# A change to a kernel

A Trainium2 kernel in raw Bass. Each change is traced through the code before it is run; then its result is given, and at the end why.

## The inputs

From the reference program:

~~~python
D_MODEL = 1024
BATCH = 1
SEQ = 2048
DEPTH = 2
N_MIXERS = 2
N_GLA = (DEPTH + 1) // 2
N_POOL = DEPTH // 2
GLA_HEADS = 4
GLA_KD = D_MODEL // 2
GLA_VD = D_MODEL
GLA_DK = GLA_KD // GLA_HEADS
GLA_DV = GLA_VD // GLA_HEADS
GLA_GATE_RANK = 16
GLA_GATE_NORMALIZER = 16.0
GLA_CHUNK = 64
GLA_IN = 2 * GLA_KD + 2 * GLA_VD + GLA_GATE_RANK
POOL_EXPAND = 2
POOL_WIDTH = POOL_EXPAND * D_MODEL
POOL_WINDOWS = (2, 4, 8, 16)
POOL_GROUPS = len(POOL_WINDOWS)
POOL_GW = POOL_WIDTH // POOL_GROUPS
DEEPNORM_ALPHA = (2.0 * DEPTH) ** 0.25
DEEPNORM_BETA = (8.0 * DEPTH) ** -0.25
LN_EPS = 1e-5
RMS_EPS = 1e-6
kernel_name = "gla_pool_interleaved_deepnorm"
_drawn_inputs = setup_inputs
def setup_inputs(seed: int = 0) -> dict:
    key = jax.random.key(seed)
    ks = jax.random.split(key, 16)
    f32 = jnp.float32
    nrm = lambda k, s, sc: (jax.random.normal(k, s, f32) * sc)
    return {
        "x": jax.random.normal(ks[0], (BATCH, SEQ, D_MODEL), f32),
        "gla_w_in": nrm(ks[1], (N_GLA, D_MODEL, GLA_IN), D_MODEL ** -0.5),
        "gla_w_gk": nrm(ks[2], (N_GLA, GLA_GATE_RANK, GLA_KD), GLA_GATE_RANK ** -0.5),
        "gla_b_gk": nrm(ks[3], (N_GLA, GLA_KD), 0.02),
        "gla_norm_w": 1.0 + nrm(ks[4], (N_GLA, GLA_DV), 0.02),
        "gla_w_out": nrm(ks[5], (N_GLA, GLA_VD, D_MODEL), GLA_VD ** -0.5 * DEEPNORM_BETA),
        "pool_w_in": nrm(ks[6], (N_POOL, D_MODEL, 2 * POOL_WIDTH), D_MODEL ** -0.5),
        "pool_w_grp": nrm(ks[7], (N_POOL, POOL_GROUPS, POOL_GW, POOL_GW), POOL_GW ** -0.5),
        "pool_b_grp": nrm(ks[8], (N_POOL, POOL_GROUPS, POOL_GW), 0.02),
        "pool_scale": 1.0 + nrm(ks[9], (N_POOL, POOL_WIDTH), 0.02),
        "pool_w_out": nrm(ks[10], (N_POOL, POOL_WIDTH, D_MODEL), POOL_WIDTH ** -0.5 * DEEPNORM_BETA),
        "ln_g": 1.0 + nrm(ks[11], (DEPTH, D_MODEL), 0.02),
        "ln_b": nrm(ks[12], (DEPTH, D_MODEL), 0.02),
    }
def setup_inputs(seed=0):
    import zlib
    import numpy as np
    out = dict(_drawn_inputs(seed))
    spreads = {}
    factors = {'gla_b_gk': 8.0, 'gla_norm_w': 8.0, 'pool_b_grp': 8.0, 'pool_scale': 8.0}
    for name, (base, spread) in spreads.items():
        noise = np.random.default_rng([zlib.crc32(name.encode()), seed]).standard_normal(out[name].shape)
        drawn = base * np.exp(spread * noise) if base else spread * noise
        out[name] = __import__('jax').numpy.asarray(drawn.astype(out[name].dtype))
    for name, factor in factors.items():
        out[name] = (out[name] * factor).astype(out[name].dtype)
    return out
~~~

## The kernel

This version passes the check below. Parts that the changes do not touch are left out, as marked.

~~~python
import concourse.bass as bass
from concourse import mybir
from contextlib import ExitStack
F32 = mybir.dt.float32
F32R = mybir.dt.float32r
I32 = mybir.dt.int32
ALU = mybir.AluOpType
ACT = mybir.ActivationFunctionType
ds = bass.ds
P = 128
SEQ = 2048
D = 1024
KT = D // P
HEADS = 4
DK = 128
# ... lines 16 to 20 left out
BLK = 512
NB = SEQ // BLK
KD = HEADS * DK
VD = HEADS * DV
POOL_W = 2048
WINDOWS = (2, 4, 8, 16)
GROUPS = len(WINDOWS)
GW = POOL_W // GROUPS
GT = GW // P
MT = POOL_W // P
PAD = max(WINDOWS)
ALPHA = 4.0 ** 0.25
LN_EPS = 1e-5
RMS_EPS = 1e-6
# ... lines 35 to 40 stand in the diff
    ROWS = 2
    QKV_LOADS = 4
    def __init__(self, nc, ctx, a):
        self.nc, self.at, self.a = nc, SBUF_START, a
        sems = lambda name, n: [ctx.enter_context(nc.semaphore(f"{name}{i}")) for i in range(n)]
        self.ps = ctx.enter_context(nc.psum_tensor("banks", [P, 8, BLK], F32))
        scratch = lambda name, shape: nc.dram_tensor(name, shape, F32).ap()
        self.w_fused = scratch("w_fused", [MT, P, KT, P])
        self.x_in = scratch("x_in", [2, 8, P, KT // 2, BLK])
        self.q_tiles, self.k2_tiles, self.kn_tiles = (
            scratch(n, [NT, P, KD]) for n in ("q_tiles", "k2_tiles", "kn_tiles"))
# ... lines 52 to 57 left out
        self.ident = self.place("ident", [P, P])
        self.correct = self.place("correct", [P, GROUPS, PAD])
# ... lines 60 to 75 left out
        self.out_hi_at, self.at = self.at, self.at + KT * D * 4
        self.out_lo_at = self.at
        self.out_raw = self.place("a_w_raw", [P, KT, D])
        self.out_loaded, self.ln_loaded = sems("out_loaded", KT // 2), sems("ln_loaded", 1)[0]
        self.at = self.ln_at
        self.b_hi, self.b_lo, self.b_raw = {}, {}, {}
        for j in ORDER:
# ... lines 83 to 86 left out
            self.b_raw[j] = self.place(f"b_raw{j}", [P, HALF_K, BLK])
        self.q, self.k2, self.kn, self.v = ({} for _ in range(4))
        self.qkv0_at = self.at
        self.place_qkv(0)
        self.qkv0_end, self.at = self.at, self.qkv0_at
        self.in_raw0 = self.place("in_raw0", [P, 2 * KT, P])
        self.in_end = self.at
        self.at = self.in_end + 2 * KT * P * 4
        self.sums = [self.place(f"h_s{n}", [P, HALF_K, P]) for n in range(1, 5)]
        self.in_loaded = sems("in_loaded", 2)
        self.x_in_stored = sems("x_in_stored", 2)
        self.q_stored, self.k_stored, self.kn_stored = (sems(n, 1)[0] for n in ("q_stored", "k_stored", "kn_stored"))
        self.head_at = self.in_end + 2 * KT * P * 4 + 4 * HALF_K * P * 4
# ... lines 100 to 105 stand in the diff
        self.mixed_stored = sems("mixed_stored", 1)[0]
        self.rows_at = SBUF_END - 4 * D * 4
        self.at = self.rows_at
        self.rows = [self.place(f"rows{s}", [P, D]) for s in range(self.ROWS)]
        self.rows_loaded = sems("rows_loaded", self.ROWS)
        self.at = self.rows_at + 2 * D * 4
# ... lines 112 to 115 left out
        self.at = self.mix_raw_at
        self.pair_raw0 = self.place("pair_raw0", [P, 2 * KT, P])
        self.pair_loaded = sems("pair_loaded", 2)
    def place(self, name, shape, dtype=F32):
        size = 4
        for n in shape[1:]:
            size *= n
        t = self.nc.alloc_sbuf_tensor_at(name, shape, dtype, offset=self.at)
        self.at += (size + 31) // 32 * 32
        return t
# ... lines 126 to 133 left out
    def load_x_pair(self, sp, raw, i):
        for b in range(2):
            sp.dma_start(raw[:, b * KT:(b + 1) * KT, :].rearrange("p (q k) t -> p q (k t)", q=2),
                         self.x_in[i // HALF_K, 2 * b:2 * b + 2, :, i % HALF_K, :].rearrange("q p n -> p q n")
                         ).then_inc(self.in_loaded[i % 2], DMA)
# ... lines 139 to 143 left out
    def load_values(self, sp, t, s):
        sp.dma_start(self.v[s][:], self.v_tiles[ds(t, 1), :, :].rearrange("o p c -> (o p) c")
                     ).then_inc(self.qkv_loaded[s], DMA)
    def load_qkv(self, sp, t, s):
        self.load_qk(sp, t, s)
        self.load_values(sp, t, s)
    def load_pair(self, sp, raw, m, s):
        z_src = self.a["pool_w_in"][0].rearrange("(k p) c -> p k c", p=P)
        sp.dma_start(raw[:, 0:KT, :], self.w_fused[m]).then_inc(self.pair_loaded[s], DMA)
# ... lines 153 to 162 left out
    nc.tensor.matmul(out, a_hi, b_lo, start=False, stop=False, skip_group_check=True)
    return nc.tensor.matmul(out, a_lo, b_hi, start=False, stop=last, skip_group_check=True)
# ... lines 165 to 174 stand in the diff
    assert p.at == p.in_end + 2 * KT * P * 4
    w_grp = p.place("p_grp", [P, GT, GW])
# ... lines 177 to 184 stand in the diff
    with ExitStack():
        held = []
        def sem(name):
            held.append(nc.alloc_semaphore("p_" + name))
            return held[-1]
        in_loaded = [sem(f"in_loaded{s}") for s in range(IN)]
        rows_loaded = [sem(f"rows_loaded{s}") for s in range(ROWS)]
        stored = p.fused_stored
        grp_loaded = [sem(f"grp_loaded{c}") for c in range(GT)]
        b_loaded = {j: sem(f"b_loaded{j}") for j in V_LOADS}
        (g_hi, g_lo, turned, hi, lo, multiplied, copied, x_turned, x_copied, pool_done, ones_in, w_summed,
         b_summed, b_hi_done) = (
            sem(n) for n in ("g_hi", "g_lo", "turned", "hi", "lo", "multiplied", "copied", "x_turned", "x_copied",
                             "pool_done", "ones_in", "w_summed", "b_summed", "b_hi_done"))
        src_in = a["pool_w_in"][0].rearrange("(k p) c -> k p c", p=P)
        v_src = a["gla_w_in"][0].rearrange("(k p) c -> p k c", p=P)
        src_grp = a["pool_w_grp"][0].rearrange("g (k p) c -> p g k c", p=P)
        turned_ps = [p.ps[:, s, :] for s in range(2)]
        out_ps = [p.ps[:, 2 + s, :] for s in range(2)]
        x_ps = [p.ps[:, 4 + 2 * s:6 + 2 * s, :].rearrange("p b (k t) -> p (b k) t", t=P) for s in range(2)]
        TILES = GROUPS * KT
        SPLIT_AT = 2
        def x_tile(n):
            return n // 4 if n % 4 == 1 else None
        def part(n):
            o, first = (n - FIRST_PART) // 2, (n - FIRST_PART) % 2 * 2
            return tuple(V_PARTS)[o], slice(first, first + 2)
        def constants(dve):
# ... lines 213 to 217 left out
            dve.wait_ge(ones_in, 2)
            nc.vector.memset(p.keep[:].rearrange("p (c s) -> p c s", s=CHUNK)[:, :, 0:1], 0.0)
# ... lines 220 to 225 stand in the diff
                def load_in(n):
                    if n >= IN:
                        sp.wait_ge(turned, n - IN + 1)
                    sp.dma_start(w_in[n % IN][:], src_in[n % KT, :, n // KT * GW:(n // KT + 1) * GW]
                                 ).then_inc(in_loaded[n % IN], DMA)
# ... lines 231 to 235 left out
                def store_x(t):
                    sp.wait_ge(x_copied, t + 1)
                    half, c, b = t // KT, t % KT // 2, t % 2
# ... lines 239 to 247 stand in the diff
                        sp.wait_ge(p.x_in_stored[s], DMA)
                    p.load_x_pair(sp, p.in_raw0, 0)
                def load_grp(g):
                    for c in range(GT):
                        if g:
                            sp.wait_ge(g_lo, (g - 1) * GT + c + 1)
# ... lines 254 to 261 stand in the diff
                    load_in(n)
                load_x(0)
                for n in range(TILES):
                    if n + IN - 1 < TILES:
                        load_in(n + IN - 1)
                    if x_tile(n) is not None and x_tile(n) + 1 < KT:
                        load_x(x_tile(n) + 1)
                    if n >= 2:
# ... lines 270 to 284 stand in the diff
                pool.wait_ge(pool_done, 1)
                nc.gpsimd.affine_select(out=p.ident[:], in_=p.ident[:], compare_op=ALU.not_equal, fill=1.0,
# ... lines 287 to 290 left out
                                        base=0, pattern=[[0, HEADS], [1, P]], channel_multiplier=-1
                                        )
# ... lines 293 to 309 stand in the diff
                s1, s2, s3, s4 = p.sums
                a11, a12, a21, a22 = (r[:, q * HALF_K:(q + 1) * HALF_K, :] for q in range(4))
                pool.wait_ge(g_lo, GROUPS * GT)
                pool.wait_ge(p.in_loaded[0], 2 * DMA)
                nc.gpsimd.tensor_tensor(s1[:], a21, a22, ALU.add).then_inc(w_summed, 1)
                nc.gpsimd.tensor_tensor(s3[:], a11, a21, ALU.subtract).then_inc(w_summed, 1)
                pool.wait_ge(w_summed, 1)
                nc.gpsimd.tensor_tensor(s2[:], s1[:], a11, ALU.subtract).then_inc(w_summed, 1)
                pool.wait_ge(w_summed, 3)
                nc.gpsimd.tensor_tensor(s4[:], a12, s2[:], ALU.subtract)
            @block.tensor
            def _(pe):
                def turn(n):
                    pe.wait_ge(in_loaded[n % IN], (n // IN + 1) * DMA)
                    if n >= 2:
                        pe.wait_ge(lo, n - 1)
                    for c in range(GT):
                        last = nc.tensor.transpose(turned_ps[n % 2][:, c * P:(c + 1) * P],
                                                   w_in[n % IN][:, c * P:(c + 1) * P], p.ident[:])
                    last.then_inc(turned, 1)
                def turn_x(t):
                    pe.wait_ge(rows_loaded[t % ROWS], (t // ROWS + 1) * DMA)
                    if t >= 2:
                        pe.wait_ge(x_copied, t - 1)
                    for k in range(KT):
# ... lines 335 to 344 stand in the diff
                    g = n // KT
                    pe.wait_ge(lo, n + 1)
                    if n >= 2:
                        pe.wait_ge(copied, n - 1)
# ... lines 349 to 354 stand in the diff
            @block.scalar
            def _(act):
                def copy_out(n):
                    act.wait_ge(multiplied, n + 1)
                    if n >= 2:
                        act.wait_ge(stored[n % 2], n // 2 * DMA)
                    nc.scalar.activation(out[n % 2][:], out_ps[n % 2], ACT.Copy).then_inc(copied, 1)
                def grp_part(g, c):
                    act.wait_ge(grp_loaded[c], (g + 1) * DMA)
                    if g >= 2:
                        act.wait_ge(multiplied, (g - 1) * KT)
                    nc.scalar.activation(grp_hi[g % 2][:, c, :], w_grp[:, c, :], ACT.Copy).then_inc(g_hi, 1)
                for n in range(TILES):
                    act.wait_ge(turned, n + 1)
                    if n >= 2:
                        act.wait_ge(multiplied, n - 1)
                    nc.scalar.activation(t_hi[n % 2][:].rearrange("p c d -> p (c d)"), turned_ps[n % 2],
                                         ACT.Copy).then_inc(hi, 1)
                    if n >= OUT_LAG:
                        copy_out(n - OUT_LAG)
                    if n == 0:
                        for c in range(GT):
                            grp_part(0, c)
                    elif 0 <= n % KT - SPLIT_AT < GT and n // KT + 1 < GROUPS:
                        grp_part(n // KT + 1, n % KT - SPLIT_AT)
                    if x_tile(n) is not None:
# ... lines 381 to 384 left out
                        nc.scalar.activation(x_out[t % 2][:], x_ps[t % 2], ACT.Copy).then_inc(x_copied, 1)
                    if n >= FIRST_PART:
# ... lines 387 to 394 stand in the diff
                    dve.wait_ge(g_hi, g * GT + c + 1)
                    nc.vector.tensor_tensor(grp_lo[g % 2][:, c, :], w_grp[:, c, :], grp_hi[g % 2][:, c, :].bitcast(F32),
                                            ALU.subtract).then_inc(g_lo, 1)
                for n in range(TILES):
                    dve.wait_ge(hi, n + 1)
                    nc.vector.tensor_tensor(t_lo[n % 2][:].rearrange("p c d -> p (c d)"), turned_ps[n % 2],
                                            t_hi[n % 2][:].rearrange("p c d -> p (c d)").bitcast(F32),
                                            ALU.subtract).then_inc(lo, 1)
# ... lines 403 to 411 stand in the diff
                        nc.vector.tensor_tensor(p.b_lo[j][:, rows, :], p.b_raw[j][:, rows, :],
                                                p.b_hi[j][:, rows, :].bitcast(F32), ALU.subtract)
# ... lines 414 to 420 stand in the diff
    UNITS = (("g", 0), ("g", 1), ("qk", 0), ("qk", 1), ("g", 2), ("qk", 2), ("qk", 3), ("g", 3))
    STEP_OF = {unit: r for r, unit in enumerate(UNITS)}
    HALF = SEQ // 2
    HALF_CHUNKS = HALF // CHUNK
    POS = {j: n for n, j in enumerate(ORDER)}
# ... lines 426 to 445 left out
    x_hi, x_lo, x_raw = p.b_hi, p.b_lo, p.b_raw
    p.at = p.in_end
    raws = [p.in_raw0, p.place("h_raw1", [P, 2 * KT, P])]
    s1, s2, s3, s4 = p.sums
    p.at = p.head_at
    e_q, e_k, sums = (p.place(f"h_{n}", [P, HALF]) for n in ("e_q", "e_k", "sums"))
    rank = p.place("h_rank", [RANK_ROWS, HALF], F32R)
    alt_at = p.at
# ... lines 454 to 467 stand in the diff
    w_gk_raw = p.place("h_w_gk_raw", [RANK_ROWS, P])
# ... lines 469 to 471 left out
    p.at = p.head_at
    rank_w = p.place("h_rank_w", [P, KT, RANK_ROWS], F32R)
    p.at = p.head_at
# ... lines 475 to 477 left out
    p.at = alt_at
    terms = p.place("h_terms", [P, 4, BLK])
    p.at = g_at
    rows = p.place("h_rows", [P, D])
    x_out = p.place("h_x_out", [P, KT, P])
    p.at = p.qkv_end
# ... lines 484 to 488 left out
    def sem(name):
        held.append(nc.alloc_semaphore("h_" + name))
        return held[-1]
    pair_loaded, g_stored = p.in_loaded, p.g_stored
    q_stored, k_stored, kn_stored = p.q_stored, p.k_stored, p.kn_stored
# ... lines 494 to 505 stand in the diff
            "silu", "normed"))
# ... lines 507 to 560 left out
    with nc.Block() as block:
        @block.sync
        def _(sp):
# ... lines 564 to 570 left out
            def load_x(e, n):
                sp.wait_ge(product_mm, 7 * (e * EPOCH - 1) + n + 1)
# ... lines 573 to 595 left out
            def store_v(i, b):
                if b:
                    sp.wait_ge(u3_added, i + 1)
                    sp.wait_ge(c21_copied, i + 1)
                else:
                    sp.wait_ge(c11_copied, i + 1)
                    sp.wait_ge(c12_added, i + 1)
                sp.dma_start(p.v_tiles[p.x_tile(2 * i + b)], v_out[i % 2][:, b, :]).then_inc(v_stored[i % 2], DMA)
            def store(scratch, m, col, n, src, stored):
                first = (m // HEADS * 2 + n) * HALF_K
                sp.dma_start(scratch[first:first + HALF_K, :, col * P:(col + 1) * P].rearrange("t p c -> p t c"),
                             src.rearrange("p (t c) -> p t c", c=P)).then_inc(stored, DMA)
            def store_gates(m):
                for j in range(2):
                    sp.wait_ge(normed, 2 * m + j + 1)
                    for n in range(2):
                        store(p.g_tiles, m, m % HEADS * 2 + j, n, gates(m)[:, 2 * j + n, :],
                              g_stored[ALT if m % HEADS == 0 else MAIN])
            def store_q(m):
                for n in range(2):
                    sp.wait_ge(q_done, 2 * m + n + 1)
                    store(p.q_tiles, m, m % HEADS, n, e_q[:, n * BLK:(n + 1) * BLK], q_stored)
            def store_k(m, n):
                sp.wait_ge(k_done[n], m + 1)
                store(p.k2_tiles, m, m % HEADS, n, k2_of(m)[:, n, :], k_stored)
            def store_kn(m):
                for n in range(2):
                    sp.wait_ge(kn_copied, 2 * m + n + 1)
                    store(p.kn_tiles, m, m % HEADS, n, kn_of(m)[:, n, :], kn_stored)
            def load_columns():
                with nc.allow_non_contiguous_dma(reason="small parameter vectors as columns"):
                    for dst, src in ((p.b_gk, a["gla_b_gk"][0].rearrange("(h d) -> d h", d=P)),
                                     (p.norm_w, a["gla_norm_w"][0].rearrange("(j d) -> d j", d=P)),
                                     (p.b_grp, a["pool_b_grp"][0].rearrange("g (m d) -> d (g m)", d=P)),
# ... lines 630 to 635 stand in the diff
            load_gk(0)
            with nc.allow_non_contiguous_dma(reason="16 columns of the gates' first factor"):
                sp.dma_start(rank_raw[:], w_src[:, :, 2 * KD + 2 * VD:2 * KD + 2 * VD + GATE_RANK]
                             ).then_inc(rank_loaded, DMA)
            for i in range(STEPS):
                e = i // EPOCH + 1
                for n in range(-1, PRODUCTS - 1):
# ... lines 643 to 650 left out
                    if n == 0 and i + 2 < STEPS:
                        sp.wait_ge(w_lo_done, parts_to(i, PRODUCTS - 1))
                        sp.wait_ge(w_hi_done, PRODUCTS * (i + 1))
                        if i:
                            sp.wait_ge(w_summed, 4 * i)
# ... lines 656 to 687 left out
                    if i == STEPS - 1 and n == 0:
                        sp.wait_ge(w_lo_done, parts_to(i, PRODUCTS - 1))
                        sp.wait_ge(w_summed, 4 * i)
                        for stored, each in ((q_stored, 2), (k_stored, 2), (kn_stored, 2)):
                            sp.wait_ge(stored, LAST * each * DMA)
                        for s in range(2):
                            sp.wait_ge(v_stored[s], V_STEPS * DMA)
                            sp.wait_ge(p.fused_stored[s], GROUPS * KT // 2 * DMA)
# ... lines 696 to 698 left out
                    if i == STEPS - 1 and n >= 1:
                        sp.wait_ge(product_mm, PRODUCTS * i + n + 1)
# ... lines 701 to 705 left out
        def _(pe):
            def free(i, j):
                o = i - 2
                if j == 1 and o >= 0:
                    if kind(o) == "v":
                        pe.wait_ge(c11_copied, o + 1)
# ... lines 712 to 717 left out
                elif j in (6, 2):
                    pe.wait_ge(seeded, i + 1)
                elif j == 7:
                    pe.wait_ge(u2_copied, i + 1)
                elif j == 3:
                    pe.wait_ge(p5_copied, i + 1)
                elif j == 4:
                    pe.wait_ge(u3_added, i + 1)
            def product(i, n):
                j = ORDER[n]
                e = i // EPOCH
                if native(i, n):
                    pe.wait_ge(w_hi_done, PRODUCTS * i + n + 1)
                    pe.wait_ge(x_loaded[n], e * DMA)
                else:
                    pe.wait_ge(w_lo_done, parts_to(i, n))
                    if e and i % EPOCH == 0 or native(i - 1, n):
                        pe.wait_ge(x_lo_done, turns_to(e, n))
# ... lines 736 to 746 left out
                last.then_inc(product_mm, 1)
            def rank_rows(i):
                half = i // EPOCH - 1
                pe.wait_ge(rank_lo, 3 * (half + 1))
                pe.wait_ge(x_lo_done, turns_to(half + 1, POS[2]))
                if half:
                    pe.wait_ge(kn_copied, 2 * HEADS * half)
                for n, parts in enumerate((((1, 0), (2, HALF_K)), ((1, 0), (5, 0), (3, HALF_K)))):
                    count = 0
                    for j, first in parts:
                        if j in (5, 3):
                            pe.wait_ge(x_lo_done, turns_to(half + 1, POS[j]))
# ... lines 759 to 800 left out
        def _(act):
            def hi_part(i, n):
                if i >= STEPS:
                    return
                act.wait_ge(*weights_ready(i, ORDER[n]))
                if i:
                    act.wait_ge(product_mm, PRODUCTS * (i - 1) + n + 1)
                parts = w_raw if native(i, n) else w_hi
                nc.scalar.activation(parts[ORDER[n]][:], weights(i, ORDER[n]), ACT.Copy).then_inc(w_hi_done, 1)
            def turn_hi(e, n):
                j = ORDER[n]
                act.wait_ge(x_loaded[n], e * DMA)
                act.wait_ge(product_mm, PRODUCTS * (e * EPOCH - 1) + n + 1)
                nc.scalar.activation(x_hi[j][:], x_raw[j][:], ACT.Copy).then_inc(x_hi_done, 1)
# ... lines 815 to 824 left out
            def seed(i):
                o = i - 2
                act.wait_ge(product_mm, PRODUCTS * i + 1)
                if o >= 0:
                    if kind(o) == "v":
                        act.wait_ge(c21_copied, o + 1)
# ... lines 831 to 834 left out
                nc.scalar.activation(bank(i, 6), bank(i, 1), ACT.Copy).then_inc(seeded, 1)
            def copy_u2(i):
                act.wait_ge(product_mm, PRODUCTS * i + POS[6] + 1)
                if kind(i) == "v":
                    if i >= 2:
                        act.wait_ge(v_stored[i % 2], i // 2 * 2 * DMA)
                    elif i == 0:
                        for s in range(2):
                            act.wait_ge(p.fused_stored[s], GROUPS * KT // 2 * DMA)
# ... lines 844 to 853 left out
                nc.scalar.activation(dst, bank(i, 6), ACT.Copy).then_inc(u2_copied, 1)
            def copy_p5(i):
                act.wait_ge(product_mm, PRODUCTS * i + POS[5] + 1)
# ... lines 857 to 869 left out
                nc.scalar.activation(dst, bank(i, 5), ACT.Copy).then_inc(p5_copied, 1)
            def copy_c11(i):
                act.wait_ge(product_mm, PRODUCTS * i + POS[2] + 1)
                nc.scalar.activation(v_out[i % 2][:, 0, N1], bank(i, 2), ACT.Copy).then_inc(c11_copied, 1)
            def copy_c21(i):
                act.wait_ge(product_mm, PRODUCTS * i + POS[4] + 1)
                nc.scalar.activation(v_out[i % 2][:, 1, N1], bank(i, 4), ACT.Copy).then_inc(c21_copied, 1)
            def copy_x(u):
# ... lines 878 to 880 left out
                nc.scalar.activation(x_out[:].rearrange("p k t -> p (k t)"), gk_ps, ACT.Copy).then_inc(x_copied, 1)
# ... lines 882 to 898 left out
            def gk_part(m):
                act.wait_ge(gk_loaded, (m + 1) * (RANK_ROWS // GATE_RANK) * DMA)
                act.wait_ge(gk_mm, 2 * m)
                nc.scalar.activation(w_gk[:], w_gk_raw[:], ACT.Copy).then_inc(gk_hi, 1)
            def log_abs(m):
# ... lines 904 to 906 left out
                act.wait_ge(columns, 4 * DMA)
# ... lines 908 to 913 left out
            def exps(m):
                h, first = m % HEADS, m // HEADS * HALF_CHUNKS
                act.wait_ge(chain, CHAINED * (m + 1))
                nc.scalar.activation(e_q[:], sums[:], ACT.Exp, scale=1.0 / GATE_NORMALIZER).then_inc(q_exp, 1)
# ... lines 918 to 920 left out
            def copy_keys(m):
# ... lines 922 to 924 left out
                for n in range(2):
                    act.wait_ge(turned, 2 * m + n + 1)
                    nc.scalar.activation(kn_of(m)[:, n, :], p.ps[:, 6 + n, :], ACT.Copy).then_inc(kn_copied, 1)
            def silu_of(m):
                i, g = step_of("g", m), gates(m)
                nc.scalar.preload_act_table_set("silu_and_others")
                act.wait_ge(product_mm, PRODUCTS * (i + 1))
# ... lines 932 to 943 left out
            def last_silu(part):
                i = STEPS - 1
                if part == 0:
                    nc.scalar.preload_act_table_set("silu_and_others")
                    act.wait_ge(product_mm, PRODUCTS * i + POS[2] + 1)
                    nc.scalar.activation(g_main[:, 0, :], bank(i, 1), ACT.Silu).then_inc(silu, 1)
                elif part == 1:
                    act.wait_ge(u3_added, i + 1)
                    nc.scalar.activation(g_main[:, 3, :], g_main[:, 3, :], ACT.Silu)
                else:
                    act.wait_ge(c12_added, i + 1)
# ... lines 955 to 961 stand in the diff
                    if n == -1:
# ... lines 963 to 966 left out
                    elif n == 0:
                        seed(i)
                    elif n == 2:
# ... lines 970 to 976 left out
                    elif i:
                        hi_part(i, PRODUCTS - 1)
                    for turn in turning(TURN_HI, i, n):
                        turn_hi(*turn)
# ... lines 981 to 1003 left out
        def _(pool):
            def sums_read(i, j):
                if native(i - 1, POS[j]):
                    pool.wait_ge(w_hi_done, PRODUCTS * (i - 1) + POS[j] + 1)
                else:
                    pool.wait_ge(w_lo_done, parts_to(i - 1, POS[j]))
            def weight_sums(i):
# ... lines 1011 to 1013 left out
                nc.gpsimd.tensor_tensor(s1[:], a21, a22, ALU.add).then_inc(w_summed, 1)
                pool.wait_ge(w_summed, 4 * (i - 1) + 1)
                sums_read(i, 6)
                nc.gpsimd.tensor_tensor(s2[:], s1[:], a11, ALU.subtract).then_inc(w_summed, 1)
                sums_read(i, 7)
                nc.gpsimd.tensor_tensor(s3[:], a11, a21, ALU.subtract).then_inc(w_summed, 1)
                sums_read(i, 3)
                pool.wait_ge(w_summed, 4 * (i - 1) + 2)
                nc.gpsimd.tensor_tensor(s4[:], a12, s2[:], ALU.subtract).then_inc(w_summed, 1)
# ... lines 1023 to 1025 left out
        def _(dve):
            def lo_part(i, n):
# ... lines 1028 to 1030 left out
                dve.wait_ge(w_hi_done, PRODUCTS * i + n + 1)
                nc.vector.tensor_tensor(w_lo[j][:], weights(i, j), w_hi[j][:].bitcast(F32), ALU.subtract
                                        ).then_inc(w_lo_done, 1)
            def turn_lo(e, n):
                j = ORDER[n]
                dve.wait_ge(x_hi_done, turns_to(e, n))
                if n in NATIVE:
                    dve.wait_ge(product_mm, PRODUCTS * e * EPOCH + n + 1)
                nc.vector.tensor_tensor(x_lo[j][:], x_raw[j][:], x_hi[j][:].bitcast(F32), ALU.subtract
                                        ).then_inc(x_lo_done, 1)
            def add_u3(i):
# ... lines 1042 to 1045 left out
                dve.wait_ge(product_mm, PRODUCTS * i + POS[7] + 1)
                dve.wait_ge(p5_copied, i + 1)
                nc.vector.tensor_tensor(dst, bank(i, 7), dst, ALU.add).then_inc(u3_added, 1)
            def add_c12(i):
# ... lines 1050 to 1053 left out
                dve.wait_ge(product_mm, PRODUCTS * i + POS[3] + 1)
                dve.wait_ge(u2_copied, i + 1)
# ... lines 1056 to 1088 left out
            def log_min(m):
                h = m % HEADS
                dve.wait_ge(ln_done, 3 * m + 1)
                dve.wait_ge(columns, 4 * DMA)
# ... lines 1093 to 1111 left out
            def queries(m):
                i = step_of("qk", m)
                dve.wait_ge(q_exp, m + 1)
                for n, src in enumerate((bank(i, 1), u2[:])):
                    if n == 0:
                        dve.wait_ge(product_mm, PRODUCTS * i + POS[2] + 1)
# ... lines 1118 to 1122 left out
            def keys_of(m, n):
# ... lines 1124 to 1129 left out
                if m == LAST:
                    dve.wait_ge(product_mm, PRODUCTS * (STEPS - 1) + 1)
                if n:
                    dve.wait_ge(u3_added, i + 1)
                else:
                    dve.wait_ge(product_mm, PRODUCTS * (i + 1))
                nc.vector.tensor_tensor(k2_of(m)[:, n, :], c22[:] if n else bank(i, 4), e_k[:, cols], ALU.mult
                                        ).then_inc(k_done[n], 1)
            def norm_of(m):
                g = gates(m)
                dve.wait_ge(silu, 3 * m + 3)
                dve.wait_ge(columns, 4 * DMA)
# ... lines 1142 to 1148 stand in the diff
            for i in range(STEPS):
                for n in range(-1, PRODUCTS - 1):
# ... lines 1151 to 1153 left out
                    elif n == 4:
                        add_u3(i)
                    elif n == 5:
                        add_c12(i)
                    for turn in turning(TURN_LO, i, n):
                        turn_lo(*turn)
# ... lines 1160 to 1165 left out
                    elif i:
# ... lines 1167 to 1185 left out
def attend_and_norm(nc, p, a, phase):
    ln_g, ln_b, raw, ln_loaded = p.ln_g, p.ln_b, p.out_raw, p.ln_loaded
    p.at = p.out_hi_at
    w_hi = p.place("a_w_hi", [P, KT, D], F32R)
    assert p.at == p.out_lo_at
    w_lo = p.place("a_w_lo", [P, KT, D], F32R)
    q, k2, kn, v, in_loaded = p.q, p.k2, p.kn, p.v, p.qkv_loaded
# ... lines 1193 to 1201 left out
    p.at = square_at
    sum_hi, sum_lo = p.place("a_sum_hi", [P, KD], F32R), p.place("a_sum_lo", [P, KD], F32R)
    p.at = sum_at
# ... lines 1205 to 1207 left out
    p.at = p.qkv0_end
# ... lines 1209 to 1213 left out
    p.at = p.qkv_end
# ... lines 1215 to 1222 left out
    p.at = p.mix_raw_at
    v_hi0, v_lo0, v_hi1, v_lo1 = (p.place(f"a_v_{n}", [P, VD], F32R) for n in ("hi0", "lo0", "hi1", "lo1"))
    v_hi, v_lo = [v_hi0, v_hi1], [v_lo0, v_lo1]
    p.at = p.out_end
    stage_rows = [p.place("a_stage_rows0", [P, 2, 2 * P])]
    assert p.at <= p.mix_raw_at
    p.at = p.keep_at
    stage_rows.append(p.place("a_stage_rows1", [P, 2, 2 * P]))
    stage_a, stage_b, stage_t = p.stage_a, p.stage_b, p.stage_t
    sem = lambda name: phase.enter_context(nc.semaphore("a_" + name))
# ... lines 1233 to 1691 left out
def pool_mix_and_out(nc, p, a, out_dram, phase):
    HALF = SEQ // 2
# ... lines 1694 to 1707 left out
    TILES = tuple(range(GT, MT)) + (1, 2, 3, 0) + (0,) + tuple(range(KT, KT + GT)) + tuple(range(GT, KT)) + tuple(range(KT + GT, MT)) + (1, 2, 3)
    x_hi, x_lo, x_raw, w_hi, w_lo = {}, {}, {}, {}, {}
# ... lines 1710 to 1712 left out
        at = p.at
        x_lo[j] = p.place(f"m_x_lo{j}", [P, HALF_K, BLK], F32R)
        p.at = at
        x_raw[j] = p.place(f"m_x_raw{j}", [P, HALF_K, BLK])
    def place_w(j):
        w_hi[j], w_lo[j] = (p.place(f"m_w_{n}{j}", [P, HALF_K, P], F32R) for n in ("hi", "lo"))
    p.at = p.mix_at
# ... lines 1720 to 1725 left out
    p.at = p.out_hi_at
# ... lines 1727 to 1735 left out
    p.at = p.scores_at
# ... lines 1737 to 1740 left out
    p.at = p.kn_at
# ... lines 1742 to 1746 left out
    p.at = p.qkv0_end
# ... lines 1748 to 1753 left out
    u2, z0, _, z1 = (p.place(f"m_{n}", [P, c]) for n, c in (("u2", BLK), ("z0", HALF), ("spare", BLK), ("z1", HALF)))
# ... lines 1755 to 1757 left out
    p.at = shared_at
    first_raw = p.place("m_first_raw", [P, HALF_K, BLK])
    p.at = shared_at
    res = [p.place(f"m_res{s}", [P, 2, D]) for s in range(3)]
    assert p.at <= p.mix_raw_at
    p.at = p.rows_at
# ... lines 1764 to 1766 left out
    p.at = p.rows_at
    out_rows = p.place("m_out_rows", [P, 2, D])
    out_terms = p.place("m_out_terms", [P, 4, BLK])
    p.at = p.rows_at
    ahead = [p.place(f"m_ahead{n}", [P, HALF_K, BLK]) for n in range(PRELOADED)]
    p.at = p.rows_at
    ln_g, ln_b = p.place("m_ln_g", [P, D]), p.place("m_ln_b", [P, D])
    sem = lambda name: phase.enter_context(nc.semaphore("m_" + name))
    stored, pair_loaded = p.mixed_stored, p.pair_loaded
# ... lines 1776 to 2241 left out
    def vector(dve, before_last_end, last_residual, last_shift, last_end):
# ... lines 2243 to 2252 left out
        def turn_lo(e, n):
# ... lines 2254 to 2257 left out
            nc.vector.tensor_tensor(x_lo[j][:], loaded(e, n), x_hi[j][:].bitcast(F32),
                                    ALU.subtract).then_inc(x_lo_done, 1)
        def window(i, n):
# ... lines 2261 to 2263 left out
            if n == 0:
                dve.wait_ge(c11_copied, i + 1)
# ... lines 2266 to 2270 left out
                if i:
                    dve.wait_ge(stored, i * DMA)
# ... lines 2273 to 2305 left out
        def add_u3(i):
            dve.wait_ge(product_mm, 7 * i + POS[7] + 1)
            dve.wait_ge(p5_copied, i + 1)
            nc.vector.tensor_tensor(z[i % 2][:, N2], bank(i, 7), z[i % 2][:, N2], ALU.add).then_inc(u3_added, 1)
        def add_c12(i):
            dve.wait_ge(product_mm, 7 * i + POS[3] + 1)
            dve.wait_ge(u2_copied, i + 1)
# ... lines 2313 to 2319 left out
        def add(i, j, b, cols, fresh):
            dve.wait_ge(product_mm, 7 * i + POS[j] + 1)
# ... lines 2322 to 2363 left out
        for i in range(STEPS):
# ... lines 2365 to 2424 left out
            for turn in turning(LO_TURNED, i, 4):
                turn_lo(*turn)
# ... lines 2427 to 2444 left out
        norm_end(STEPS - 1, 1)
    return load_first, load_second, sync, tensor, scalar, gpsimd, vector
# ... lines 2447 to 2454 stand in the diff
            with nc.Block() as block:
                @block.sync
                def _(sp):
                    mix[0](sp, *attend[0](sp, load_first, load_second))
                @block.tensor
                def _(pe):
                    mix[1](pe, *attend[1](pe))
                @block.scalar
                def _(act):
                    mix[2](act, *attend[2](act))
                @block.gpsimd
                def _(pool):
# ... lines 2467 to 2469 left out
                def _(dve):
# ... lines 2471 to 2486 left out
~~~

## The check

Each version is built for the chip and then run in the instruction-level simulator with its race detector on. The run must end, and the outputs must be finite and agree with the reference within bounds. A version can fail by a data race, a semaphore race, a deadlock, NaN or inf, wrong values, a read of memory that it has not written, or a refusal by the build. The simulator fills memory that was never written with NaN and refuses most reads of bytes that still belong to an earlier tile.

## Change 1, to the kernel above

~~~diff
--- before.py
+++ after.py
@@ -35,6 +35,7 @@
 SBUF_START, SBUF_END = 16512, 229344
 PRODUCTS = 7
 HALF_K = KT // 2
+PREPARED = 2
 ORDER = (1, 5, 6, 2, 7, 3, 4)
 DMA = 16
 class Program:
@@ -100,6 +101,15 @@
         self.qkv1_at = self.at = self.head_at + self.qkv0_end - self.qkv0_at
         self.place_qkv(1)
         self.qkv_end = self.at
+        self.w_hi, self.w_lo, self.w_raw = {}, {}, {}
+        for j in ORDER:
+            self.w_hi[j] = self.place(f"h_w_hi{j}", [P, HALF_K, P], F32R)
+            at = self.at
+            self.w_raw[j] = self.place(f"h_w_raw{j}", [P, HALF_K, P])
+            self.at = at
+            self.w_lo[j] = self.place(f"h_w_lo{j}", [P, HALF_K, P], F32R)
+        self.w_end = self.at
+        self.w_hi_done, self.w_lo_done, self.last_copied = (sems(n, 1)[0] for n in ("w_hi_done", "w_lo_done", "last_copied"))
         self.qkv_loaded = sems("qkv_loaded", 2)
         self.fused_stored, self.g_stored, self.x1_stored = (
             sems(n, 2) for n in ("fused_stored", "g_stored", "x1_stored"))
@@ -165,10 +175,12 @@
 def prepare(nc, p, a):
     IN, ROWS = 4, 2
     V_LOADS = {1: (0, 0), 7: (0, BLK), 3: (HALF_K, BLK), 2: (HALF_K, 0)}
-    V_LOADS_AT = {6: 1, 8: 7, 11: 3, 14: 2}
+    V_FIRST = 3
     V_PARTS = {1: 4, 7: 8, 5: 12, 3: 12, 6: 16, 2: 16, 4: 16}
     FIRST_PART = 18
     PAIR_AT = 23
+    W_PARTS_AT = {30: 0, 31: 1}
+    WARM = (5, 4)
     OUT_LAG = 2
     p.at = p.in_end
     w_in = [p.place(f"p_in{s}", [P, GW]) for s in range(IN)]
@@ -177,8 +189,10 @@
     out = [p.place(f"p_out{s}", [P, GW]) for s in range(2)]
     x_out = [p.place(f"p_x{s}", [P, KT, P]) for s in range(2)]
     rows = [p.place(f"p_rows{s}", [P, D]) for s in range(ROWS)]
-    grp_hi = [p.place(f"p_grp_hi{s}", [P, GT, GW], F32R) for s in range(2)]
-    grp_lo = [p.place(f"p_grp_lo{s}", [P, GT, GW], F32R) for s in range(2)]
+    grp_hi, grp_lo = [], []
+    for s in range(2):
+        grp_hi.append(p.place(f"p_grp_hi{s}", [P, GT, GW], F32R))
+        grp_lo.append(p.place(f"p_grp_lo{s}", [P, GT, GW], F32R))
     t_hi = [p.place(f"p_t_hi{s}", [P, GT, P], F32R) for s in range(2)]
     t_lo = [p.place(f"p_t_lo{s}", [P, GT, P], F32R) for s in range(2)]
     assert p.at <= SBUF_END
@@ -220,6 +234,15 @@
             for g, w in enumerate(WINDOWS):
                 for t in range(w - 1):
                     nc.vector.memset(p.correct[:, g, t:t + 1], w / (t + 1.0))
+        def store_fused(sp, n):
+            sp.dma_start(p.w_fused[n // KT * GT:(n // KT + 1) * GT, :, n % KT, :].rearrange("m p c -> p m c"),
+                         out[n % 2][:].rearrange("p (m c) -> p m c", c=P)).then_inc(stored[n % 2], DMA)
+        def last_copy():
+            n = TILES - 1
+            nc.scalar.activation(out[n % 2][:], out_ps[n % 2], ACT.Copy).then_inc(p.last_copied, 1)
+        def last_store(sp):
+            sp.wait_ge(p.last_copied, 1)
+            store_fused(sp, TILES - 1)
         with nc.Block() as block:
             @block.sync
             def _(sp):
@@ -239,9 +262,9 @@
                     sp.dma_start(p.x_in[half, 2 * b:2 * b + 2, :, c, :].rearrange("q p n -> p q n"),
                                  x_out[t % 2][:].rearrange("p (q k) t -> p q (k t)", q=2)
                                  ).then_inc(p.x_in_stored[t % 2], DMA)
-                def load_values(j):
+                def load_values(j, n):
                     k, c = V_LOADS[j]
-                    sp.dma_start(p.b_raw[j][:], v_src[:, k:k + HALF_K, 2 * KD + c:2 * KD + c + BLK]
+                    sp.dma_start(p.b_raw[j][:, n, :], v_src[:, k + n, 2 * KD + c:2 * KD + c + BLK]
                                  ).then_inc(b_loaded[j], DMA)
                 def load_first_pair():
                     for s in range(2):
@@ -254,8 +277,7 @@
                         sp.dma_start(w_grp[:, c, :], src_grp[:, g, c, :]).then_inc(grp_loaded[c], DMA)
                 def store(n):
                     sp.wait_ge(copied, n + 1)
-                    sp.dma_start(p.w_fused[n // KT * GT:(n // KT + 1) * GT, :, n % KT, :].rearrange("m p c -> p m c"),
-                                 out[n % 2][:].rearrange("p (m c) -> p m c", c=P)).then_inc(stored[n % 2], DMA)
+                    store_fused(sp, n)
                 load_in(0)
                 load_grp(0)
                 for n in range(1, IN - 1):
@@ -270,15 +292,14 @@
                         store(n - 2)
                     if x_tile(n) is not None and x_tile(n) >= 1:
                         store_x(x_tile(n) - 1)
-                    if n in V_LOADS_AT:
-                        load_values(V_LOADS_AT[n])
+                    if 0 <= n - V_FIRST < len(V_LOADS) * HALF_K:
+                        load_values(tuple(V_LOADS)[(n - V_FIRST) // HALF_K], (n - V_FIRST) % HALF_K)
                     if n == PAIR_AT:
                         load_first_pair()
                     if n % KT == 0 and n // KT + 1 < GROUPS:
                         load_grp(n // KT + 1)
-                for n in (TILES - 2, TILES - 1):
-                    store(n)
                 store_x(KT - 1)
+                store(TILES - 2)
             @block.gpsimd
             def _(pool):
                 nc.gpsimd.memset(p.ident[:], 0.0).then_inc(pool_done, 1)
@@ -293,17 +314,17 @@
                 b11, b12, b22, b21 = (p.b_raw[j] for j in V_LOADS)
                 t1, t2, t3, t4 = (p.b_raw[j] for j in (5, 6, 7, 4))
                 for j in (1, 7):
-                    pool.wait_ge(b_loaded[j], DMA)
+                    pool.wait_ge(b_loaded[j], HALF_K * DMA)
                 for k in range(HALF_K):
                     nc.gpsimd.tensor_tensor(t1[:, k, :], b12[:, k, :], b11[:, k, :], ALU.subtract).then_inc(b_summed, 1)
                 pool.wait_ge(b_summed, HALF_K)
-                pool.wait_ge(b_loaded[3], DMA)
+                pool.wait_ge(b_loaded[3], HALF_K * DMA)
                 for k in range(HALF_K):
                     nc.gpsimd.tensor_tensor(t3[:, k, :], b22[:, k, :], b12[:, k, :], ALU.subtract).then_inc(b_summed, 1)
                 for k in range(HALF_K):
                     nc.gpsimd.tensor_tensor(t2[:, k, :], b22[:, k, :], t1[:, k, :], ALU.subtract).then_inc(b_summed, 1)
                 pool.wait_ge(b_summed, 3 * HALF_K)
-                pool.wait_ge(b_loaded[2], DMA)
+                pool.wait_ge(b_loaded[2], HALF_K * DMA)
                 for k in range(HALF_K):
                     nc.gpsimd.tensor_tensor(t4[:, k, :], b21[:, k, :], t2[:, k, :], ALU.subtract).then_inc(b_summed, 1)
                 r = p.in_raw0
@@ -335,10 +356,15 @@
                         last = nc.tensor.transpose(x_ps[t % 2][:, k, :], rows[t % ROWS][:, k * P:(k + 1) * P],
                                                    p.ident[:])
                     last.then_inc(x_turned, 1)
+                def warm(count):
+                    for _ in range(count):
+                        nc.tensor.matmul(out_ps[1][:, 0:P], p.ident[:], p.ident[:], start=True, stop=True)
                 pe.wait_ge(pool_done, 2)
+                warm(WARM[0])
                 turn(0)
+                warm(WARM[1])
                 for n in range(TILES):
-                    if n + 1 < TILES:
+                    if 0 < n < TILES - 1:
                         turn(n + 1)
                     if x_tile(n) is not None:
                         turn_x(x_tile(n))
@@ -349,6 +375,8 @@
                     for c in range(GT):
                         if n % KT == 0:
                             pe.wait_ge(g_lo, g * GT + c + 1)
+                        if n == 0 and c == 2:
+                            turn(1)
                         last = split_product(nc, out_ps[n % 2], t_hi[n % 2][:, c, :], t_lo[n % 2][:, c, :],
                                              grp_hi[g % 2][:, c, :], grp_lo[g % 2][:, c, :], c == 0, c == GT - 1)
                     last.then_inc(multiplied, 1)
@@ -387,8 +415,16 @@
                         j, rows = part(n)
                         act.wait_ge(b_summed, V_PARTS[j])
                         nc.scalar.activation(p.b_hi[j][:, rows, :], p.b_raw[j][:, rows, :], ACT.Copy).then_inc(b_hi_done, 1)
-                for n in range(TILES - OUT_LAG, TILES):
-                    copy_out(n)
+                    if n in W_PARTS_AT:
+                        o = W_PARTS_AT[n]
+                        if o:
+                            act.wait_ge(w_summed, 1)
+                        else:
+                            act.wait_ge(p.in_loaded[0], 2 * DMA)
+                        act.wait_ge(multiplied, (GROUPS - 1) * KT)
+                        nc.scalar.activation(p.w_hi[ORDER[o]][:], (p.in_raw0[:, 0:HALF_K, :], p.sums[0][:])[o], ACT.Copy
+                                             ).then_inc(p.w_hi_done, 1)
+                copy_out(TILES - 2)
             @block.vector
             def _(dve):
                 def grp_part(g, c):
@@ -403,9 +439,15 @@
                     if n == 0:
                         for c in range(GT):
                             grp_part(0, c)
+                    if n == 1:
                         constants(dve)
-                    elif 0 <= n % KT - SPLIT_AT < GT and n // KT + 1 < GROUPS:
+                    if 0 <= n % KT - SPLIT_AT < GT and n // KT + 1 < GROUPS:
                         grp_part(n // KT + 1, n % KT - SPLIT_AT)
+                    if n in W_PARTS_AT:
+                        o = W_PARTS_AT[n]
+                        dve.wait_ge(p.w_hi_done, o + 1)
+                        nc.vector.tensor_tensor(p.w_lo[ORDER[o]][:], (p.in_raw0[:, 0:HALF_K, :], p.sums[0][:])[o],
+                                                p.w_hi[ORDER[o]][:].bitcast(F32), ALU.subtract).then_inc(p.w_lo_done, 1)
                     if n >= FIRST_PART:
                         j, rows = part(n)
                         dve.wait_ge(b_hi_done, n - FIRST_PART + 1)
@@ -414,7 +456,8 @@
         for s in held:
             nc.gpsimd.sem_clear(s)
             nc.release_semaphore(s)
-def project(nc, p, a):
+        return last_copy, last_store
+def project(nc, p, a, last_copy, last_store):
     V_STEPS = NT // 2
     EPOCH = V_STEPS
     STEPS = 3 * EPOCH
@@ -454,14 +497,8 @@
     k2_out, kn_out = (p.place(f"h_{n}_out", [P, 2, BLK]) for n in ("k2", "kn"))
     c22 = p.place("h_c22", [P, BLK])
     assert p.at == p.qkv_end
-    w_hi, w_lo, w_raw = {}, {}, {}
-    for j in ORDER:
-        w_hi[j] = p.place(f"h_w_hi{j}", [P, HALF_K, P], F32R)
-        at = p.at
-        w_raw[j] = p.place(f"h_w_raw{j}", [P, HALF_K, P])
-        p.at = at
-        w_lo[j] = p.place(f"h_w_lo{j}", [P, HALF_K, P], F32R)
-    g_at = p.at
+    w_hi, w_lo, w_raw = p.w_hi, p.w_lo, p.w_raw
+    g_at = p.at = p.w_end
     g_main = p.place("h_g_main", [P, 4, BLK])
     u2 = p.place("h_u2", [P, BLK])
     rank_raw = p.place("h_rank_raw", [P, KT, GATE_RANK])
@@ -494,12 +531,13 @@
     x_loaded = [sem(f"x_loaded{n}") for n in range(PRODUCTS)]
     v_stored = [sem(f"v_stored{s}") for s in range(2)]
     k_done = [sem(f"k_done{n}") for n in range(2)]
-    (columns, w_summed, w_hi_done, w_lo_done, x_hi_done, x_lo_done, product_mm, seeded, p5_copied, u2_copied, c11_copied, c21_copied,
+    w_hi_done, w_lo_done = p.w_hi_done, p.w_lo_done
+    (columns, w_summed, x_hi_done, x_lo_done, product_mm, seeded, p5_copied, u2_copied, c11_copied, c21_copied,
      u3_added, c12_added, rows_loaded, x_turned, x_copied, x_stored, x_summed, terms_stored, rank_loaded, rank_hi, rank_lo, rank_mm,
      rank_rounded, rank_ready, gk_loaded, gk_hi, gk_lo, gk_mm, ln_done, chain, scanned, ends_read, q_exp, exps_ready, q_done,
      turned, kn_copied, silu, normed) = (
         sem(n) for n in (
-            "columns", "w_summed", "w_hi_done", "w_lo_done", "x_hi_done", "x_lo_done", "product_mm", "seeded", "p5_copied",
+            "columns", "w_summed", "x_hi_done", "x_lo_done", "product_mm", "seeded", "p5_copied",
             "u2_copied", "c11_copied", "c21_copied", "u3_added", "c12_added", "rows_loaded", "x_turned", "x_copied", "x_stored", "x_summed", "terms_stored",
             "rank_loaded", "rank_hi", "rank_lo", "rank_mm", "rank_rounded", "rank_ready", "gk_loaded", "gk_hi", "gk_lo",
             "gk_mm", "ln_done", "chain", "scanned", "ends_read", "q_exp", "exps_ready", "q_done", "turned", "kn_copied",
@@ -630,6 +668,7 @@
                                      (p.scale, a["pool_scale"][0].rearrange("(m d) -> d m", d=P))):
                         sp.dma_start(dst[:], src).then_inc(columns, DMA)
             load_rows(KT)
+            last_store(sp)
             for s in range(2):
                 sp.wait_ge(p.x_in_stored[s], NT // 4 * DMA)
             load_pair(1)
@@ -955,7 +994,8 @@
                     nc.scalar.activation(g_main[:, 1, :], g_main[:, 1, :], ACT.Silu).then_inc(silu, 1)
                     act.wait_ge(product_mm, PRODUCTS * STEPS)
                     nc.scalar.activation(g_main[:, 2, :], bank(i, 4), ACT.Silu).then_inc(silu, 1)
-            for n in range(PRODUCTS):
+            last_copy()
+            for n in range(PREPARED, PRODUCTS):
                 hi_part(0, n)
             for i in range(STEPS):
                 for n in range(-1, PRODUCTS - 1):
@@ -1142,7 +1182,7 @@
                 for j in range(2):
                     nc.vector.tensor_scalar(g[:, 2 * j:2 * j + 2, :], g[:, 2 * j:2 * j + 2, :], p.norm_w[:, j:j + 1], None,
                                             ALU.mult).then_inc(normed, 1)
-            for n in range(PRODUCTS):
+            for n in range(PREPARED, PRODUCTS):
                 lo_part(0, n)
             x_terms(0, 0)
             x_terms(0, 1)
@@ -2447,8 +2487,7 @@
 def gla_pool_trunk(nc, a, out_dram):
     with ExitStack() as ctx:
         p = Program(nc, ctx, a)
-        prepare(nc, p, a)
-        project(nc, p, a)
+        project(nc, p, a, *prepare(nc, p, a))
         with ExitStack() as phase:
             attend = attend_and_norm(nc, p, a, phase)
             load_first, load_second, *mix = pool_mix_and_out(nc, p, a, out_dram, phase)
~~~

### Trace

1. Hunks in order.
   - `PREPARED = 2` is added.
   - `Program` now places `w_hi/w_raw/w_lo` after `qkv_end` and owns `w_hi_done`, `w_lo_done` and `last_copied`.
   - Value loads become 16 quarter loads from n=3, with thresholds `HALF_K * DMA`.
   - `W_PARTS_AT` and `WARM` are added.
   - `grp_hi`/`grp_lo` are interleaved by slot.
   - `store_fused`, `last_copy` and `last_store` are added.
   - The SP tail is shortened.
   - PE gets `warm`, and `turn(1)` moves into product 0.
   - ACT and DVE make weight parts 0 and 1 at n=30 and 31.
   - `constants` moves to n=1.
   - `project` uses the shared tiles and semaphores, issues the last store and copy, and starts its parts at 2.

2. Do the early weight tiles land on live bytes? Offsets are from `head_at` = `in_end` + 16384.
   - `p_grp` ends exactly at `head_at`.
   - `out` is 0–4096, `x_out` 4096–12288, `rows` 12288–20480.
   - The new order gives hi0 20480–28672, lo0 28672–36864, hi1 36864–45056, lo1 45056–53248, then `t_hi`/`t_lo` to 61440.
   - In `project`, three [P,1024] tiles, rank, `k2_out`/`kn_out` and `c22` add 12288+4096+8192+2048 = 26624, and `assert p.at == p.qkv_end` fixes `qkv_end` there.
   - `w_hi[1]`, `w_lo[1]`, `w_hi[5]`, `w_lo[5]` take 26624–34816, wholly inside slot 0, used by groups 0 and 2.
   - Group 2 ends with product 23, and `act.wait_ge(multiplied, (GROUPS - 1) * KT)` asks for 24. DVE follows through `w_hi_done`. Slot 0 is free.

3. Are the sources of those parts ready?
   - Part 0 reads `in_raw0[:, 0:HALF_K]` after `in_loaded[0]` reaches 32, which is its two loads issued at n=23.
   - Part 1 reads `sums[0]` after `w_summed` reaches 1. Pool issues s1 first, and its queue is FIFO.
   - s1 overwrites `p_grp` only after `g_lo` 16.
   - Products 1 and 5 take a11 and s1, in line with `sums_read`'s order; the body of `weights` is left out.
   - Counts continue: two increments here, then `range(PREPARED, PRODUCTS)` supplies 3 to 7, as `lo_part`'s `PRODUCTS * i + n + 1` expects.

4. Can the quarter loads starve a wait?
   - SP loads j=1 at n=3–6, 7 at 7–10, 3 at 11–14, 2 at 15–18.
   - The waits become 64, the full total for each semaphore, so partial counts cannot satisfy them.
   - ACT's first part at n=18 needs `b_summed` 4, hence loads through n=10. At n=26 it needs 16, hence loads through n=18.
   - SP at trip n waits for `copied` n-1, which ACT issues at trip n before its part. No cycle.

5. Does `turn(1)` inside product 0 deadlock?
   - Product 0 needs `lo` 1 and `g_lo` up to 3 before it. ACT and DVE at n=0 make all four group parts with no wait for `turned` 2.
   - Trips n=1..30 then turn 2..31, so all 32 happen once.
   - Transposes go to bank 1 while the group is open in bank 2, so no accumulation bits are shared.
   - `warm` writes bank 3 from the ready `ident`; product 1 opens that bank with a fresh start on the same in-order engine.

6. `constants` at n=1 still waits for `ones_in` 2. The next `if` excludes n=0 and n=1 because n % KT − 2 is negative. Group parts are unaffected.

7. Who still drains the output pair? ACT's loop copies 0..29, the tail copies 30, so `copied` reaches 31, matching `store(30)`. Tile 31 moves to `last_copy`. `fused_stored[1]` still reaches 16 stores = 256 through `last_store`, and `stored` is not among the cleared `held` semaphores.

8. Which waits left with tile 31's copy? The old `copy_out(31)` had `act.wait_ge(multiplied, n + 1)` and `act.wait_ge(stored[n % 2], n // 2 * DMA)`, that is `multiplied` 32 and `stored[1]` ≥ 240. `last_copy` contains only the activation and its increment. The first wait is covered if the Block's end drains the engines; the surrounding code relies on that already, since `s4` carries no increment yet is used in `project`.

9. Is the second covered? It protects `out[1]`, at 2048–4096, against the DMA that `store(29)` issued from the same bytes.
   - Stores on slot 1 are 1, 3, ..., 29: fifteen, so 240 means store 29 has finished.
   - ACT's last wait on `stored[1]` is in `copy_out(29)`: 14 × 16 = 224, which covers stores up to 27.
   - `copy_out(30)` waits on `stored[0]`, which counts only even tiles and is met by store 28, before store 29.
   - SP issues `store(29)` at n=31, then `store_x(7)` and `store(30)`, and waits for neither fused store.

10. Could the Block boundary order that DMA?
   - The Trainium skill's DMA page says the ordering an author has is the completion semaphore. SP, the issuing engine here, going idle is not the landing of its DMA.
   - The kernel treats it so: in `project`, `copy_u2` at i=0 waits for both `fused_stored` at 256, and SP waits for `x_in_stored`, although both sets were issued in the earlier Block. The semaphores cleared after the Block are `p_` ones, and `stored` is deliberately kept outside.

11. In `project`, ACT's printed body begins with `last_copy()` after definitions, so no wait precedes the write of `out[1]`. The read by store 29 and this write are unordered. The elapsed time may be several microseconds in practice, but no increment links them.

12. Bank 3 is also read by `last_copy` while PE may begin products 1 and 5 at once, their weights being prepared. The mapping `bank` is left out, so no conflict is claimed. Product 2 onward needs `w_hi_done` 3, which follows `last_copy` on ACT.

13. Forecast: the weight parts, loads and turned order hold. The dropped `stored[1]` ≥ 240 leaves `last_copy` writing `out[1]` unordered against `store(29)`'s read, and a detector based on ordering should report a data race. The remaining doubt is whether the Block's end also settles outstanding DMAs, or whether only overlap in time counts.

Verdict before the run: it fails with a data race (chance of passing: 33 in 100).

### Result

The version failed with a data race.

~~~text
RaceCondition: Single-core race (core 0)
WRITE(p_out1_133) without proper synchronization with prior op READ(p_out1_133) that updates fused_stored1 to 240, but this WRITE only waited on fused_stored1 >= 224. The prior op is SDMA packets on HWDGE queue of SP (qSPDynamicHW) engines 0,1,2,3,4,5,6,7,8,9,10,11,12,13,14,15 (#110 on engine 0).
Prior Instruction I-344 :  SP DMACopy wait:S[p_copied]>=30 out=[dt.float32@w_fused_set+1573504:[[1024, 128], [131072, 4], [1, 128]]] in=[dt.float32@p_out1_133_set:[[512, 128], [128, 4], [1, 128]]] queue=qSPDynamicHW mode=Copy oob_is_err=True cce_op=AluOpType.bypass single_packet=False ant_dge_precooked=True  update:S[fused_stored1]+=16
Current Instruction I-4746 : ACT Activation out=[dt.float32@p_out1_133_set:[[512, 128], [1, 512]]] in=[dt.float32@banks_set+1536:[[4096, 128], [1, 512]], 0, 1, 0] func=ActivationFunctionType.Copy  update:S[last_copied0]++1
~~~

## Trying a fix

Steps 8, 9 and 11 found it. I-344 is `store(29)`, raising `fused_stored1` to 240; I-4746 is `last_copy`, which increments `last_copied0`. Its 224 dates from `copy_out(29)`. The repair can supply 31 // 2 * 16 = 240 on ACT, at the moved copy, where `stored` remains alive.

~~~diff
--- before.py
+++ after.py
@@ -238,6 +238,7 @@
             sp.dma_start(p.w_fused[n // KT * GT:(n // KT + 1) * GT, :, n % KT, :].rearrange("m p c -> p m c"),
                          out[n % 2][:].rearrange("p (m c) -> p m c", c=P)).then_inc(stored[n % 2], DMA)
-        def last_copy():
+        def last_copy(act):
             n = TILES - 1
+            act.wait_ge(stored[n % 2], n // 2 * DMA)
             nc.scalar.activation(out[n % 2][:], out_ps[n % 2], ACT.Copy).then_inc(p.last_copied, 1)
         def last_store(sp):
@@ -995,5 +996,5 @@
                     act.wait_ge(product_mm, PRODUCTS * STEPS)
                     nc.scalar.activation(g_main[:, 2, :], bank(i, 4), ACT.Silu).then_inc(silu, 1)
-            last_copy()
+            last_copy(act)
             for n in range(PREPARED, PRODUCTS):
                 hi_part(0, n)
~~~

The wait orders the read by `store(29)` before the write of `out[1]`. It cannot deadlock: fifteen earlier stores supply 240, and only the sixteenth needs `last_copied`. That sixteenth increment is ordered after the wait. The remaining risk is a second fault the first one hid: bank 3, read by `last_copy` while the first two products of `project` may run, since the mapping `bank` is left out. That keeps some doubt. Chance of passing: 85 in 100.

The patched version passed the check.

The run confirms that a wait for 240 on ACT orders the write of `out[1]` after the read by `store(29)`; the patched version was not run on a chip. This cures the fault. It adds no more order than needed: the moved copy gets back the store wait of the old `copy_out(31)`, and the prepared weight parts and the late copy stay. The forecast's bank 3 risk rested on the left-out `bank`; no conflict was reported.

## Why change 1 failed

The rule is that a compute engine may overwrite a DMA's source only where its write is ordered after the completion of the DMA that reads it, for instance by its own wait for the completion increment or through another engine. The message reports that this order is missing. Before the change, `act.wait_ge(stored[n % 2], n // 2 * DMA)` in `copy_out(31)` protected `out[1]`.

On a chip nothing else printed orders the pair, so a late read could put tile 31's values in tile 29's part of `w_fused`; how often was not run.

The trace in hindsight. Steps 8 and 9 decided it. Step 10 is false in "both sets were issued in the earlier Block": of the 32 fused stores 31 were, and store 31 is issued by `last_store` in `project`. The result settles step 13's doubt: for the checker, the Block's end does not count as completion of store 29. Step 8's "if the Block's end drains the engines" holds for the checker, since the patched version passes without the `multiplied` wait. Step 12 left a conflict open because `bank` is left out; the patched version keeps that order and passes.

To carry over. When an operation moves away from the code that made its waits, as the last trip of a double-buffered copy does here, list every wait it made. For each one, check that it is made again or that something else still orders the operation. For a buffer read by a DMA, compare the count that the overwrite needs with the latest value that the writing engine has waited for, itself or through another engine.
